# A change to a kernel

A Trainium2 kernel in raw Bass. Each change is traced through the code before it is run; then its result is given, and at the end why.

## The inputs

From the reference program:

~~~python
D_MODEL = 1024
BATCH = 1
SEQ = 128
DEPTH = 2
DEC_BATCH = 1
DEC_SEQ = 128
PAST_LEN = 128
GRID_W = 64
D_CONV = 512
N_HEADS = 8
HEAD_DIM = 64
V_DIM = 2 * HEAD_DIM
ATTN_W = N_HEADS * V_DIM
AXIS_DIM = HEAD_DIM // 2
ROPE_BASE = 10000.0
Q_BLOCK = 128
D_FF = 2816
N_EXPERTS = 8
TOP_K = 2
D_FF_EXPERT = 1408
N_DENSE = (DEPTH + 1) // 2
N_MOE = DEPTH // 2
ALPHA = (2 * DEPTH) ** 0.25
BETA = (8 * DEPTH) ** -0.25
LN_EPS = 1e-5
D_IN = 3 * D_CONV + 3 * ATTN_W + 2 * D_MODEL
IN_SPLITS = [D_CONV, 2 * D_CONV, 3 * D_CONV, 3 * D_CONV + ATTN_W, 3 * D_CONV + 2 * ATTN_W,
             3 * D_CONV + 3 * ATTN_W, 3 * D_CONV + 3 * ATTN_W + D_MODEL]
kernel_name = 'hybrid_diffusion_conv_diffattn_step'
_drawn_inputs = setup_inputs
def setup_inputs(seed: int = 0) -> dict:
    key = jax.random.key(seed)
    ks = iter(jax.random.split(key, 40))
    def nrm(shape, scale):
        return jax.random.normal(next(ks), shape, jnp.float32) * scale
    d = D_MODEL
    return {
        'x_prompt': nrm((BATCH, SEQ, d), 1.0),
        'x_sample': nrm((DEC_BATCH, DEC_SEQ, d), 1.0),
        'cache_k': nrm((DEC_BATCH, DEPTH, N_HEADS, PAST_LEN, V_DIM), 1.0),
        'cache_v': nrm((DEC_BATCH, DEPTH, N_HEADS, PAST_LEN, V_DIM), 1.0),
        'c': nrm((DEC_BATCH, d), 1.0),
        'c_ctx': nrm((d,), 1.0),
        'ln_in_g': 1.0 + nrm((d,), 0.02),
        'ln_in_b': nrm((d,), 0.02),
        'ada_w': nrm((DEPTH, d, 6 * d), 0.5 * d ** -0.5),
        'ada_b': nrm((DEPTH, 6 * d), 0.02),
        'w_in': nrm((DEPTH, d, D_IN), d ** -0.5),
        'conv_w': nrm((DEPTH, 3, D_CONV), 0.5),
        'conv_b': nrm((DEPTH, D_CONV), 0.02),
        'w_conv_out': nrm((DEPTH, D_CONV, d), D_CONV ** -0.5),
        'lam_q1': nrm((DEPTH, HEAD_DIM), 0.1),
        'lam_k1': nrm((DEPTH, HEAD_DIM), 0.1),
        'lam_q2': nrm((DEPTH, HEAD_DIM), 0.1),
        'lam_k2': nrm((DEPTH, HEAD_DIM), 0.1),
        'subln_g': 1.0 + nrm((DEPTH, V_DIM), 0.02),
        'w_attn_out': nrm((DEPTH, ATTN_W, d), ATTN_W ** -0.5),
        'w_out': nrm((DEPTH, d, d), BETA * d ** -0.5),
        'ln1_g': 1.0 + nrm((DEPTH, d), 0.02),
        'ln1_b': nrm((DEPTH, d), 0.02),
        'ln2_g': 1.0 + nrm((DEPTH, d), 0.02),
        'ln2_b': nrm((DEPTH, d), 0.02),
        'ffn_w_gate': nrm((N_DENSE, d, D_FF), d ** -0.5),
        'ffn_w_up': nrm((N_DENSE, d, D_FF), d ** -0.5),
        'ffn_w_down': nrm((N_DENSE, D_FF, d), BETA * D_FF ** -0.5),
        'moe_router': nrm((N_MOE, d, N_EXPERTS), d ** -0.5),
        'moe_w_gate': nrm((N_MOE, N_EXPERTS, d, D_FF_EXPERT), d ** -0.5),
        'moe_w_up': nrm((N_MOE, N_EXPERTS, d, D_FF_EXPERT), d ** -0.5),
        'moe_w_down': nrm((N_MOE, N_EXPERTS, D_FF_EXPERT, d), BETA * D_FF_EXPERT ** -0.5),
    }
def setup_inputs(seed=0):
    import zlib
    import numpy as np
    out = dict(_drawn_inputs(seed))
    spreads = {}
    factors = {'ln_in_b': 2.677,
     'conv_b': 31.312,
     'lam_q1': 7.013,
     'lam_k1': 8.0,
     'lam_q2': 6.765,
     'lam_k2': 8.0,
     'subln_g': 39.687,
     'ln_in_g': 2.774}
    for name, (base, spread) in spreads.items():
        noise = np.random.default_rng([zlib.crc32(name.encode()), seed]).standard_normal(out[name].shape)
        drawn = base * np.exp(spread * noise) if base else spread * noise
        out[name] = __import__('jax').numpy.asarray(drawn.astype(out[name].dtype))
    for name, factor in factors.items():
        out[name] = (out[name] * factor).astype(out[name].dtype)
    return out
~~~

## The kernel

This version passes the check below. Parts that the changes do not touch are left out, as marked.

~~~python
import math
from contextlib import ExitStack
import concourse.bass as bass
from concourse import mybir
F32 = mybir.dt.float32
F32R = mybir.dt.float32r
ALU = mybir.AluOpType
ACT = mybir.ActivationFunctionType
AX_X = mybir.AxisListType.X
P = 128
D = 1024
KD = D // P
T = 128
G = 2
DEPTH = 2
# ... lines 16 to 22 left out
NE = 8
DENSE_PARTS = 2816 // FF
COL = 512
D_IN = 6656
IN_BLOCKS = D_IN // COL
ADA_BLOCKS = 6 * D // COL
QUAD = 4
# ... lines 30 to 33 left out
ALPHA = (2 * DEPTH) ** 0.25
EPS = 1e-5
SCALE = HD ** -0.5
SLOTS = 3
PARTS = 4
UNIT = 1024
DOWN = [(0, 4), (4, 8), (8, 11)]
CHUNKS = len(DOWN)
PER_EXPERT = 2 * CHUNKS + len(DOWN)
JOBS = HEADS * G
IDLE = 8
PASSES = NE + 3
B_GB, B_GC, B_U, B_Q, B_K, B_V, B_GCONV, B_GATTN = 0, 1, 2, 3, 5, 7, 9, 11
# ... lines 47 to 49 left out
def program(nc, a, out):
    with ExitStack() as ctx:
        def sb(name, shape, dt=F32):
            return ctx.enter_context(nc.sbuf_tensor(name, shape, dt))
        def sem(name):
            return ctx.enter_context(nc.semaphore(name))
# ... lines 56 to 67 left out
        ident = sb("ident", [P, P])
# ... lines 69 to 78 left out
        st = sb("st", [P, G, 2, 6])
        mv = sb("mv", [P, G, 2])
        sd = sb("sd", [P, G + 1])
        rstd = sb("rstd", [P, G])
# ... lines 83 to 96 left out
        rs = sb("rs", [P, 8, G])
        one_hot = sb("one_hot", [P, G, NE])
        before = sb("before", [P, P])
# ... lines 100 to 110 left out
        bank = [ctx.enter_context(nc.psum_tensor(f"bank{i}", [P, COL], F32)) for i in range(8)]
        x_rows = nc.dram_tensor("x_rows", [(PASSES + 1) * P, D], F32, kind="Internal").ap()
        gate_rows = nc.dram_tensor("gate_rows", [2 * DEPTH, G, D], F32, kind="Internal").ap()
# ... lines 114 to 117 left out
        gate_bc = [[flat[:, b * 1024:(b + 1) * 1024] for b in bs] for bs in ((B_K, B_K + 1), (B_U, B_GATTN + 1))]
        h = flat[:, B_GCONV * 1024:B_GCONV * 1024 + G * FF].rearrange("p (g f) -> p g f", g=G)
        tokens = flat[:, B_K * 1024:(B_K + 2) * 1024].rearrange("p (g d) -> p g d", g=G)
        slot_no = cache[:, 0, 0, :]
        last_terms = cache[:, 0, 3:3 + 2 * G, :].rearrange("p (i g) t -> p i g t", i=2)
# ... lines 123 to 128 stand in the diff
        p_buf = att[:, 1024:1536].rearrange("p (b k) -> p b k", b=2)
        pT_buf = att[:, 1536:2048].rearrange("p (b k) -> p b k", b=2)
        vec_rows, bias_rows, c_rows = (flat[:, 12288 + i * P:12288 + (i + 1) * P] for i in range(3))
        ln_gb = [flat[:, b * 1024:(b + 2) * 1024].rearrange("p (w d) -> p w d", w=2) for b in (B_GCONV, 0, 0, 0, 0)]
# ... lines 133 to 154 left out
        raw_in = [[sem(f"raw_in{i}_{u}") for u in range(2)] for i in range(SLOTS)]
        hi_done = sem("hi_done")
        lo_done = sem("lo_done")
        parts_free = sem("parts_free")
        in_out0 = sem("in_out0")
        in_out1 = sem("in_out1")
        ld_vec, ld_x, ld_small, ld_lam = sem("ld_vec"), sem("ld_x"), sem("ld_small"), sem("ld_lam")
        ld_c, ld_cache, ld_ln = sem("ld_c"), sem("ld_cache"), sem("ld_ln")
        stored, kv_kept = sem("stored"), sem("kv_kept")
        ident_ok, const_ok = sem("ident_ok"), sem("const_ok")
        pool_s, dve_s, act_s = sem("pool_s"), sem("dve_s"), sem("act_s")
        c_zero, c_t, silu_ok, cond_zero, ada_sum, ada_out = (
            sem(n) for n in ("c_zero", "c_t", "silu_ok", "cond_zero", "ada_sum", "ada_out"))
        vec_t, vec_ok = sem("vec_t"), sem("vec_ok")
        stats_ok, std_ok, nmr_ok, xhat_ok, x_ok = (sem(n) for n in ("stats_ok", "std_ok", "nmr_ok", "xhat_ok", "x_ok"))
        group_out = sem("group_out")
        ada_cols, ada_kept, coef_ok = sem("ada_cols"), sem("ada_kept"), sem("coef_ok")
        xhat_t, mod_act, mod_dve, mod_hi, mod_ok = (sem(n) for n in ("xhat_t", "mod_act", "mod_dve", "mod_hi", "mod_ok"))
        gcu_ok, conv_t, conv_f, conv_hi, conv_ok = (
            sem(n) for n in ("gcu_ok", "conv_t", "conv_f", "conv_hi", "conv_ok"))
        conv_out = sem("conv_out")
        lam_dot, lam_exp, roped = sem("lam_dot"), sem("lam_exp"), sem("roped")
        j_qk, j_qkT, j_s, j_max, j_exp, j_p, j_pT, j_pTc, j_o, j_oc, j_sq = (
            sem(n) for n in ("j_qk", "j_qkT", "j_s", "j_max", "j_exp", "j_p", "j_pT", "j_pTc", "j_o", "j_oc", "j_sq"))
        j_s0 = sem("j_s0")
        osd_ok, on_ok, oT_t, oT_hi, oT_ok = (sem(n) for n in ("osd_ok", "on_ok", "oT_t", "oT_hi", "oT_ok"))
        merged, m_t, m_hi, m_ok = (sem(n) for n in ("merged", "m_t", "m_hi", "m_ok"))
        gate_t, gate_row, gate_kept = sem("gate_t"), sem("gate_row"), sem("gate_kept")
        gate_in = [sem("gate_in0"), sem("gate_in1")]
        g_silu, h_ok, hT_t, hT_hi_ok, hT_ok = (sem(n) for n in ("g_silu", "h_ok", "hT_t", "hT_hi_ok", "hT_ok"))
# ... lines 185 to 190 stand in the diff
        xt_t, xt_ok, mask_ok, pos_mm, plan_ok, rows_ok = (sem(n) for n in ("xt_t", "xt_ok", "mask_ok", "pos_mm", "plan_ok", "rows_ok"))
        rows_zero, x_sent, x_in, gx_t, gx_hi, gx_ok = (sem(n) for n in ("rows_zero", "x_sent", "x_in", "gx_t", "gx_hi", "gx_ok"))
        y_ok, y_sent, y_kept, y_gated = (sem(n) for n in ("y_ok", "y_sent", "y_kept", "y_gated"))
        y_in = [[sem(f"y_in{i}_{g}") for g in range(G)] for i in range(2)]
        idle_zero, r_col, r_max, r_exp = (sem(n) for n in ("idle_zero", "r_col", "r_max", "r_exp"))
# ... lines 196 to 256 left out
        def multiplied(eng, q, s, unit=PARTS - 1):
            eng.wait_ge(parts_free, q * (PARTS * SLOTS) + (PARTS * s + unit + 1 + PARTS))
        block = ctx.enter_context(nc.Block())
        @block.sync
        def _(sp):
# ... lines 262 to 302 left out
            def y_store(p, done):
                sp.wait_ge(y_ok, p * 2 + 2)
                sp.dma_start(y_rows[bass.ds(p * P, P), :], y_slot).then_inc(done, 16)
# ... lines 306 to 325 left out
            last_pass = sp.value_load(plan[0:1, 0:1], min_val=NE - 1, max_val=PASSES - 1)
# ... lines 327 to 330 left out
            for half in range(2):
                for g, done in enumerate((fin_ok, x_ok)):
                    sp.wait_ge(done, 2 * DEPTH * g + half + 1)
                    sp.dma_start(out[g][0][:, half * COL:(half + 1) * COL], x[:, g, half * COL:(half + 1) * COL]).then_inc(stored, 16)
            sp.wait_ge(kv_kept, 64 * DEPTH)
            sp.wait_ge(stored, 16 * 2 * G)
        @block.gpsimd
        def _(pool):
            n_self = [0]
            def then(ins):
                n_self[0] += 1
                ins.then_inc(pool_s, 1)
                pool.wait_ge(pool_s, n_self[0])
# ... lines 344 to 348 left out
            pool.sem_inc(ident_ok, 1)
# ... lines 350 to 354 left out
            pool.sem_inc(const_ok, 1)
# ... lines 356 to 359 left out
            pool.dma_start(bias_rows[0:DEPTH * 6 * KD, :], a["ada_b"].rearrange("l (n p) -> (l n) p", p=P)).then_inc(ld_vec, 16)
# ... lines 361 to 378 left out
            pool.sem_inc(const_ok, 1)
# ... lines 380 to 382 left out
            def load_ln(n):
                g, b = [(a["ln_in_g"], a["ln_in_b"]), (a["ln1_g"][0], a["ln1_b"][0]), (a["ln2_g"][0], a["ln2_b"][0]),
                        (a["ln1_g"][1], a["ln1_b"][1]), (a["ln2_g"][1], a["ln2_b"][1])][n]
                pool.dma_start(ln_gb[n][:, 0, :], g.unsqueeze(0).to_broadcast([P, D])).then_inc(ld_ln, 16)
                pool.dma_start(ln_gb[n][:, 1, :], b.unsqueeze(0).to_broadcast([P, D])).then_inc(ld_ln, 16)
            def make_x(n):
# ... lines 389 to 393 left out
                pool.sem_inc(x_ok, 1)
            for l in range(DEPTH):
# ... lines 396 to 417 left out
                for n in (2 * l, 2 * l + 1):
                    if n % 2:
                        pool.wait_ge(merged, 2 * l + 2)
                    for g in range(G):
                        pool.dma_start(gate_bc[n % 2][g], gate_rows[n, g:g + 1, :].to_broadcast([P, D])).then_inc(gate_in[n % 2], 16)
# ... lines 423 to 438 left out
            pool.wait_ge(ld_ln, 32 * 2 * DEPTH)
            for i in range(2 * G):
                pool.wait_ge(gx_t, i + 2)
                g = i // 2
                then(pool.tensor_tensor(x[:, g, :], x[:, g, :] if i % 2 else xhat[:, g, :], ln_gb[3][:, i % 2, :],
                                        ALU.add if i % 2 else ALU.mult))
            pool.sem_inc(x_ok, 1)
            load_ln(4)
            pool.wait_ge(y_kept, 16)
            pool.wait_ge(rows_go, 1)
            for g in range(G):
# ... lines 450 to 455 stand in the diff
            def then(ins):
                act_n[0] += 1
                ins.then_inc(act_s, 1)
                act.wait_ge(act_s, act_n[0])
            def hi(q, s, units=range(PARTS), kind=FULL):
                for unit in units:
                    at, n = cut(kind, unit)
# ... lines 463 to 466 left out
                    at += half * 2 * UNIT
                    nc.scalar.activation(w_hi[:, unit, 0:n], raw[:, r, at:at + n], ACT.Copy).then_inc(hi_done, 1)
            def ln_std(n, g):
                act.wait_ge(stats_ok, G * n + g + 1)
                nc.scalar.activation(sd[:, g:g + 1], mv[:, g, 1:2], ACT.Sqrt, bias=eps_c[:, 0:1]).then_inc(std_ok, 1)
            def ln_scale(n, g):
# ... lines 473 to 475 left out
                for half in range(2):
                    at = slice(half * COL, (half + 1) * COL)
                    nc.scalar.activation(xhat[:, g, at], x[:, g, at], ACT.Identity, bias=nmr[:, g:g + 1], scale=rstd[:, g:g + 1])\
                        .then_inc(xhat_ok, 1)
            def modulate(n, g):
                act.wait_ge(xhat_t, 2 * (G * n + g) + 1)
                for k in range(4):
                    ins = nc.scalar.activation(modulated[:, g, k, :], bank[4 * g][:, k * T:(k + 1) * T], ACT.Identity,
                                               bias=modB[:, n, k, g:g + 1], scale=modA[:, n, k, g:g + 1])
                ins.then_inc(mod_act, 1)
            def modulated_hi(n, g, half):
# ... lines 487 to 489 left out
                at = slice(4 * half, 4 * half + 4)
                nc.scalar.activation(xT_hi[:, at, g, :], modulated[:, g, at, :], ACT.Copy).then_inc(mod_hi, 1)
# ... lines 492 to 513 left out
            def ada_copy(i):
# ... lines 515 to 517 left out
                nc.scalar.activation(ada_rows[:, ROWS_AT[i], :], bank[ADA][:, :], ACT.Copy).then_inc(ada_out, 1)
            def gates_in_rows(l):
                act.wait_ge(gate_t, l + 1)
                nc.scalar.activation(ada_rows[0:KD, 0, :], bank[0][0:KD, :], ACT.Copy).then_inc(gate_row, 1)
            def expert(q, ec, last):
                for j in range(PER_EXPERT):
# ... lines 524 to 527 left out
                    if j in (2, 4, 6):
                        c = j // 2 - 1
                        k0, k1 = DOWN[c]
                        act.wait_ge(hT_t, ec * CHUNKS + (c + 1))
                        for g in range(G):
                            ins = nc.scalar.activation(hT_hi[:, k0:k1, g, :],
                                                       bank[2 + g][:, 0:(k1 - k0) * T].rearrange("p (k t) -> p k t", t=T),
                                                       ACT.Copy)
# ... lines 536 to 538 left out
                    if j in (0, 2, 4):
                        n = WIDE[j // 2]
                        multiplied(act, q + j // SLOTS, j % SLOTS)
# ... lines 542 to 544 left out
            def gathered(p):
                for i in range(2):
                    act.wait_ge(gx_t, p + 1)
                    nc.scalar.activation(xT_hi[:, 4 * i:4 * i + 4, 0, :], four(bank[i]), ACT.Copy).then_inc(gx_hi, 1)
            def one_pass(q, p, last):
                for j in range(PER_EXPERT):
                    nq, ns, n = q + (j + 1) // SLOTS, (j + 1) % SLOTS, (KINDS + [FULL])[j + 1]
                    ahead = j < PER_EXPERT - 1 or not last
                    if j in (3, 5, 7):
                        c = (j - 3) // 2
                        k0, k1 = DOWN[c]
                        act.wait_ge(hT_t, (p + DENSE_PARTS) * CHUNKS + (c + 1))
                        nc.scalar.activation(hT_hi[:, k0:k1, 0, :], bank[4 + c % 2][:, 0:(k1 - k0) * T].rearrange("p (k t) -> p k t", t=T),
                                             ACT.Copy).then_inc(hT_hi_ok, 1)
                    if ahead:
                        hi(nq, ns, (0, 1), n)
                    if j == 2 and last:
                        act.wait_ge(back_t, 1)
                        nc.scalar.activation(last_selT, bank[5][:, 0:G * P].rearrange("p (g t) -> p g t", g=G), ACT.Copy)\
# ... lines 564 to 588 stand in the diff
                        nc.scalar.activation(h[:, 0, c * COL:c * COL + n], bank[c % 2][:, 0:n], ACT.Silu).then_inc(g_silu, 1)
            act.wait_ge(c_zero, 1)
            act.dma_start(c_rows[0:KD, :], a["c_ctx"].rearrange("(n p) -> n p", p=P)).then_inc(ld_c, 16)
            act.dma_start(c_rows[KD:2 * KD, :], a["c"][0].rearrange("(n p) -> n p", p=P)).then_inc(ld_c, 16)
# ... lines 593 to 596 left out
            at = G * (QUAD - 1)
            nc.scalar.activation(cond_st[:, :, at:at + G], cond[:, :, :].rearrange("p g k -> p k g"), ACT.Copy).then_inc(silu_ok, 1)
# ... lines 599 to 604 left out
            for l in range(DEPTH):
# ... lines 606 to 617 left out
                def evacuated(pos):
                    b, banks = ORDER_IN[pos], in_banks(pos)
                    multiplied(act, *slot(l, pos))
                    if b < B_GCONV:
                        if b == B_V:
                            act.wait_ge(x_ok, 2 * l + 1)
                        nc.scalar.activation(blk(b, 0), banks[0][:, :], ACT.Copy).then_inc(in_out0, 1)
# ... lines 625 to 627 left out
                def conv_part(c):
                    act.wait_ge(conv_f, KC * l + c + 1)
                    nc.scalar.activation(hT_hi[:, c, :, :], conv_res(c), ACT.Copy).then_inc(conv_hi, 1)
                def qk_kept(j):
# ... lines 632 to 635 left out
                    nc.scalar.activation(qkT[:, j % 2, 0:n], bank[QK][:, 0:n], ACT.Copy).then_inc(j_qkT, 1)
# ... lines 637 to 651 left out
                def heads_std(half):
                    act.wait_ge(j_sq, JOBS * l + JOBS // 2 * (half + 1))
                    at = slice(JOBS // 2 * half, JOBS // 2 * (half + 1))
                    nc.scalar.activation(osd[:, at], osq[:, at], ACT.Sqrt, bias=eps_c[:, 0:1], scale=1.0 / VD).then_inc(osd_ok, 1)
                def heads_turned(some):
                    for i in some:
                        act.wait_ge(oT_t, 4 * l + i + 1)
                        k0 = 4 - 4 * (i // 2)
                        nc.scalar.activation(hT_hi[:, k0:k0 + 4, i % 2, :], four(bank[i]), ACT.Copy,
                                             scale=sublng[:, l:l + 1]).then_inc(oT_hi, 1)
# ... lines 662 to 709 left out
                else:
                    act.wait_ge(slot_mm, 1)
                    nc.scalar.activation(slot_no, bank[3][:, P:2 * P], ACT.Copy).then_inc(slot_ok, 1)
# ... lines 713 to 718 left out
                    nc.scalar.activation(rs[:, 2, :], rs[:, 2, :], ACT.Exp).then_inc(r_exp, 1)
                    act.sem_inc(y_sent, 16)
                    for i, picked in enumerate((sel_half, gx_t)):
                        act.wait_ge(picked, 1)
                        nc.scalar.activation(xT_hi[:, 4 * i:4 * i + 4, 0, :], four(bank[i]), ACT.Copy).then_inc(gx_hi, 1)
                    one_pass(q0, 0, False)
                    act.wait_ge(plan_ok, 1)
                    last_pass = act.value_load(plan[0:1, 0:1], min_val=NE - 1, max_val=PASSES - 1)
# ... lines 727 to 732 left out
                    act.wait_ge(rstd_ok, 1)
                    nc.scalar.activation(before[:, :], ident[:, :], ACT.Copy, scale=rstd[:, 0:1]).then_inc(diag_ok, 1)
# ... lines 735 to 738 left out
        def _(dve):
            dve_n = [0]
            V = nc.vector
            def then(ins):
                dve_n[0] += 1
                ins.then_inc(dve_s, 1)
                dve.wait_ge(dve_s, dve_n[0])
            def lo(q, s, units=range(PARTS), kind=FULL):
                for unit in units:
                    at, n = cut(kind, unit)
# ... lines 749 to 753 left out
            def statistics(g):
                for half in range(2):
                    ins = V.bn_stats(st[:, g, half, :], x[:, g, half * COL:(half + 1) * COL])
                then(ins)
                V.bn_aggr(mv[:, g, :], st[:, g, :, :].rearrange("p a b -> p (a b)")).then_inc(stats_ok, 1)
# ... lines 759 to 774 left out
            def modulated_rests(n, g, half):
                dve.wait_ge(mod_hi, 2 * (G * n + g) + half + 1)
                at = slice(4 * half, 4 * half + 4)
                V.tensor_tensor(xT_lo[:, at, g, :], modulated[:, g, at, :], xT_hi[:, at, g, :].bitcast(F32), ALU.subtract)\
                    .then_inc(mod_ok, 1)
            def residual_norm(n, q):
# ... lines 781 to 785 left out
                def added(g, half):
                    at = slice(half * COL, (half + 1) * COL)
# ... lines 788 to 831 left out
            def expert(q, ec, last):
                for j in range(PER_EXPERT):
# ... lines 834 to 837 left out
                    if j in (2, 4, 6):
                        c = j // 2 - 1
                        k0, k1 = DOWN[c]
                        dve.wait_ge(hT_hi_ok, ec * CHUNKS + (c + 1))
# ... lines 842 to 848 left out
                    if j in (1, 3, 5):
                        c, n = j // 2, WIDE[j // 2]
                        multiplied(dve, q + j // SLOTS, j % SLOTS)
                        dve.wait_ge(g_silu, ec * CHUNKS + (c + 1))
# ... lines 853 to 856 left out
            def route():
# ... lines 858 to 873 left out
                dve.sem_inc(mask_ok, 1)
                then(V.tensor_tensor(rs[:, 2, :], rs[:, 1, :], rs[:, 0, :], ALU.subtract))
                dve.sem_inc(r_max, 1)
# ... lines 877 to 889 left out
            def places():
# ... lines 891 to 911 left out
                V.tensor_scalar(row_no[:, :, :], row_f[:, :, :], float(NE * P), None, ALU.add).then_inc(rows_ok, 1)
            def passes():
# ... lines 914 to 916 left out
                for i in range(PASSES - NE):
                    then(V.scalar_tensor_tensor(out=chosen, in0=rank, scalar=float(i), in1=wide[:, 0, NE:2 * NE], op0=ALU.is_equal, op1=ALU.mult))
                    then(V.tensor_tensor_reduce(out=junk, in0=chosen, in1=iota[:, :], scale=1.0, scalar=float(NE), op0=ALU.mult,
                                                op1=ALU.add, accum_out=plan_f[:, NE + i:NE + i + 1]))
                then(V.tensor_copy(plan[:, :], plan_f[:, :]))
                dve.sem_inc(plan_ok, 1)
                then(V.tensor_scalar(off[:, 0:1], plan_f[:, 0:1], -float(P), float(NE * P + 1), ALU.mult, ALU.add))
                then(V.tensor_scalar(last_rel[:, :, :], row_f[:, :, :], off[:, 0:1], None, ALU.add))
            def gathered(p, halves=range(2)):
                for i in halves:
                    dve.wait_ge(gx_hi, p * 2 + (i + 1))
                    V.tensor_tensor(xT_lo[:, 4 * i:4 * i + 4, 0, :], four(bank[i]),
                                    xT_hi[:, 4 * i:4 * i + 4, 0, :].bitcast(F32), ALU.subtract).then_inc(gx_ok, 1)
            def back_selected():
                dve.wait_ge(slot_ok, 1)
                for i in range(2):
                    for g in range(G):
                        ins = V.tensor_scalar(last_terms[:, i, g, :], slot_no, last_rel[:, i, g:g + 1], rs[:, 3 + i, g:g + 1],
                                              ALU.is_equal, ALU.mult)
                then(ins)
                V.tensor_tensor(last_sel, last_terms[:, 0], last_terms[:, 1], ALU.add).then_inc(back_sel, 1)
            def one_pass(q, p, last, between={}):
                for j in range(PER_EXPERT):
                    nq, ns, n = q + (j + 1) // SLOTS, (j + 1) % SLOTS, (KINDS + [FULL])[j + 1]
                    ahead = j < PER_EXPERT - 1 or not last
                    if j in (3, 5, 7):
                        c = (j - 3) // 2
                        k0, k1 = DOWN[c]
                        dve.wait_ge(hT_hi_ok, (p + DENSE_PARTS) * CHUNKS + (c + 1))
                        V.tensor_tensor(hT_lo[:, k0:k1, 0, :], bank[4 + c % 2][:, 0:(k1 - k0) * T].rearrange("p (k t) -> p k t", t=T),
                                        hT_hi[:, k0:k1, 0, :].bitcast(F32), ALU.subtract).then_inc(hT_ok, 1)
                    if ahead:
                        lo(nq, ns, (0, 1), n)
                    if j == 7 and not last:
                        gathered(p + 1)
                    if ahead:
# ... lines 953 to 958 stand in the diff
                        c, n = j // 2, WIDE[j // 2]
                        multiplied(dve, q + j // SLOTS, j % SLOTS)
# ... lines 961 to 998 stand in the diff
                t4 = [rope_t[:, i * 256:(i + 1) * 256].rearrange("p (m c i) -> p m c i", c=2, i=16) for i in range(4)]
                cos = rope[:, 0, :].rearrange("p (c i) -> p c i", c=2).unsqueeze(1).to_broadcast([P, 8, 2, 16])
                sin = rope[:, 1, :].rearrange("p (c i) -> p c i", c=2).unsqueeze(1).to_broadcast([P, 8, 2, 16])
# ... lines 1002 to 1008 left out
            def rotate_sums(b):
                x1, x2, t4, _, _ = rotated(b)
                V.tensor_tensor(x1, t4[0], t4[1], ALU.subtract)
                then(V.tensor_tensor(x2, t4[2], t4[3], ALU.add))
# ... lines 1013 to 1017 left out
            def ada_keep(i, cols):
                b0, b1 = GROUPS[i]
                l, v, at = b0 // ADA_BLOCKS, b0 % ADA_BLOCKS // 2, b0 % QUAD
                bias = biasT[:, 4 * b0:4 * b1].rearrange("p (b c) -> p b c", c=4).unsqueeze(3).to_broadcast([P, b1 - b0, 4, G])
                then(V.tensor_tensor(adaT[:, l, v:v + (b1 - b0) // 2, :, :].rearrange("p v (h c) g -> p (v h) c g", h=2),
                                     cols.rearrange("p (c b g) -> p b c g", b=QUAD, g=G)[:, at:at + b1 - b0], bias, ALU.add))
                dve.sem_inc(ada_kept, 1)
# ... lines 1025 to 1031 left out
            def coefficients(n):
# ... lines 1033 to 1039 left out
                dve.sem_inc(coef_ok, 1)
            coefficients(0)
            for l in range(DEPTH):
# ... lines 1043 to 1056 left out
                def evacuated(pos):
                    b = ORDER_IN[pos]
                    multiplied(dve, *slot(l, pos))
                    if b == B_V:
                        dve.wait_ge(x_ok, 2 * l + 1)
# ... lines 1062 to 1083 left out
                def heads_scaled(half):
                    at = slice(JOBS // 2 * half, JOBS // 2 * (half + 1))
# ... lines 1086 to 1088 left out
                    V.tensor_tensor(o, o, ors[:, at].unsqueeze(2).to_broadcast([P, 8, VD]), ALU.mult).then_inc(on_ok, 1)
                def heads_rests(some):
                    for i in some:
                        dve.wait_ge(oT_hi, 4 * l + i + 1)
                        k0 = 4 - 4 * (i // 2)
                        at = (slice(None), slice(k0, k0 + 4), i % 2, slice(None))
                        V.scalar_tensor_tensor(out=hT_lo[at], in0=four(bank[i]), scalar=sublng[:, l:l + 1],
                                               in1=hT_hi[at].bitcast(F32), op0=ALU.mult, op1=ALU.subtract).then_inc(oT_ok, 1)
# ... lines 1097 to 1103 left out
                def difference(j):
# ... lines 1105 to 1109 left out
                    V.scalar_tensor_tensor(out=p_buf[:, y, 0:n], in0=e_buf[:, y, 1, 0:n], scalar=rsum[:, r, 1:2],
                                           in1=e_buf[:, y, 0, 0:n], op0=ALU.mult, op1=ALU.add).then_inc(j_p, 1)
# ... lines 1112 to 1117 left out
                for tick in range(1, TICKS + 1):
                    pos, unit = divmod(tick - 1, PARTS)
                    if tick == 3:
# ... lines 1121 to 1123 left out
                        for i in range(2):
                            ins = V.tensor_tensor_reduce(out=lamv[:, 2 * i, :], in0=lamv[:, 2 * i, :], in1=lamv[:, 2 * i + 1, :],
                                                         scale=1.0, scalar=0.0, op0=ALU.mult, op1=ALU.add,
# ... lines 1127 to 1150 left out
                    if unit == 3 and pos - 1 in ROTATED:
                        rotate_sums(ORDER_IN[pos - 1])
                        dve.sem_inc(roped, 1)
                    if tick == GCU_AT:
# ... lines 1155 to 1157 left out
                        dve.sem_inc(gcu_ok, 1)
# ... lines 1159 to 1177 left out
                def merge(half):
# ... lines 1179 to 1182 left out
                    V.tensor_tensor(work[:, B_GCONV + half, :], work[:, B_GCONV + half, :], work[:, B_GATTN + half, :], ALU.add)\
                        .then_inc(merged, 1)
                def merged_rests(some):
                    for i in some:
                        dve.wait_ge(m_hi, 4 * l + i + 1)
                        at = (slice(None), slice(4 * (i // 2), 4 * (i // 2) + 4), i % 2, slice(None))
                        V.tensor_tensor(xT_lo[at], four(bank[i]), xT_hi[at].bitcast(F32), ALU.subtract).then_inc(m_ok, 1)
# ... lines 1190 to 1205 left out
                else:
# ... lines 1207 to 1211 left out
                    gathered(0, (1,))
                    lo(q0, 0, (3,))
                    one_pass(q0, 0, False, {2: passes, 4: gates})
                    last_pass = dve.value_load(plan[0:1, 0:1], min_val=NE - 1, max_val=PASSES - 1)
# ... lines 1216 to 1222 stand in the diff
                pe.matmul(o, hi, wh, start=start, stop=False)
                pe.matmul(o, lo, wh, start=False, stop=False)
                return pe.matmul(o, hi, wl, start=False, stop=stop)
            def unit_ready(q, s, unit):
# ... lines 1227 to 1229 left out
            def idle_products(n, b=2):
                for i in range(n):
                    ins = pe.matmul(bank[b][:, :], idle[:, 0:P], idle[:, :], start=i == 0, stop=i == n - 1)
                return ins
# ... lines 1234 to 1307 left out
            def expert(q, ec, start, last, norm):
                def transpose_h(c):
                    k0, k1 = DOWN[c]
                    pe.wait_ge(h_ok, ec * CHUNKS + (c + 1))
# ... lines 1312 to 1316 left out
                for j in range(2 * CHUNKS):
                    jq, js, c = q + j // SLOTS, j % SLOTS, j // 2
                    n = WIDE[c]
                    if j % 2 == 0:
                        if c:
                            pe.wait_ge(g_silu, ec * CHUNKS + c)
# ... lines 1323 to 1330 left out
                    else:
                        if c:
                            pe.wait_ge(hT_ok, ec * CHUNKS + c)
# ... lines 1334 to 1337 left out
                for d, (k0, k1) in enumerate(DOWN):
                    if d == 2:
                        pe.wait_ge(hT_ok, ec * CHUNKS + CHUNKS)
# ... lines 1341 to 1347 left out
            def gather(p):
                pe.wait_ge(x_in, p * 16)
                for k in range(KD):
                    ins = pe.transpose(bank[k // 4][:, (k % 4) * T:(k % 4 + 1) * T], x_slot[:, k * P:(k + 1) * P], ident[:, :])
                ins.then_inc(gx_t, 1)
            def one_pass(q, p, first, last):
                hc = (p + DENSE_PARTS) * CHUNKS
                def transpose_h(c):
                    k0, k1 = DOWN[c]
                    pe.wait_ge(h_ok, hc + (c + 1))
                    for k in range(k0, k1):
                        ins = pe.transpose(bank[4 + c % 2][:, (k - k0) * T:(k - k0 + 1) * T], h[:, 0, k * P:(k + 1) * P], ident[:, :])
                    ins.then_inc(hT_t, 1)
                for j in range(2 * CHUNKS):
# ... lines 1362 to 1374 left out
                    if j == 1 and last:
                        pe.wait_ge(back_sel, 1)
                        pe.wait_ge(hT_ok, hc)
                        for g in range(G):
                            ins = pe.transpose(bank[5][:, g * P:(g + 1) * P], last_sel[:, g, :], ident[:, :])
                        ins.then_inc(back_t, 1)
                    if j == 4 and last:
                        pe.wait_ge(back_ok, 1)
                    if j in (2, 4):
# ... lines 1384 to 1389 stand in the diff
                    for unit in rows(q + j // SLOTS, j % SLOTS, [bank[6:8]], hT_hi, hT_lo, k0, k1, d == 0, d == CHUNKS - 1):
                        pass
                    if d == 0:
                        transpose_h(CHUNKS - 1)
                        if not last:
                            pe.wait_ge(g_silu, hc + CHUNKS)
                            gather(p + 1)
            ACC = [bank[4:6], bank[6:8]]
            pe.sem_inc(parts_free, PARTS)
            pe.wait_ge(ident_ok, 1)
            pe.wait_ge(ld_c, 32)
            pe.transpose(bank[7][:, 0:P], c_rows, ident[:, :]).then_inc(c_t, 1)
            pe.wait_ge(silu_ok, 2)
            def ada_half(h):
# ... lines 1404 to 1409 left out
                at = G * (QUAD - 1 - v)
                for j in range(4):
                    c0 = 2 * seat_half * UNIT + j * COL
                    ins = pe.matmul(bank[ADA][32 * j:32 * j + 32, :], cond_st[:, 4 * half + j, at:at + 32], raw[:, r, c0:c0 + COL],
# ... lines 1414 to 1425 left out
            pe.transpose(bank[6][:, P:2 * P], bias_rows, ident[:, :]).then_inc(vec_t, 1)
# ... lines 1427 to 1434 left out
            for l in range(DEPTH):
# ... lines 1436 to 1564 left out
                if l:
                    pe.matmul(bank[3][:, P:2 * P], all_ones[:, :], before[:, :], start=True, stop=False)
                    pe.matmul(bank[3][:, P:2 * P], all_ones[:, :], ident[:, :], start=False, stop=True).then_inc(slot_mm, 1)
# ... lines 1568 to 1572 left out
                else:
# ... lines 1574 to 1593 left out
                    idle_products(IDLE, 0)
# ... lines 1595 to 1604 left out
                    idle_products(3, 0)
# ... lines 1606 to 1614 left out
                    one_pass(q0, 0, True, False)
                    pe.wait_ge(plan_ok, 1)
                    last_pass = pe.value_load(plan[0:1, 0:1], min_val=NE - 1, max_val=PASSES - 1)
                    with pe.Fori(1, last_pass) as p:
# ... lines 1619 to 1640 stand in the diff
        "conv_w", "conv_b", "w_conv_out", "lam_q1", "lam_k1", "lam_q2", "lam_k2", "subln_g", "w_attn_out", "w_out",
        "ln1_g", "ln1_b", "ln2_g", "ln2_b", "ffn_w_gate", "ffn_w_up", "ffn_w_down", "moe_router", "moe_w_gate",
        "moe_w_up", "moe_w_down"]
_OUTS = [(1, T, D), (1, T, D), (1, DEPTH, HEADS, T, VD), (1, DEPTH, HEADS, T, VD)]
# ... lines 1645 to 1666 left out
~~~

## The check

Each version is built for the chip and then run in the instruction-level simulator with its race detector on. The run must end, and the outputs must be finite and agree with the reference within bounds. A version can fail by a data race, a semaphore race, a deadlock, NaN or inf, wrong values, a read of memory that it has not written, or a refusal by the build. The simulator fills memory that was never written with NaN and refuses most reads of bytes that still belong to an earlier tile.

## Change 1, to the kernel above

~~~diff
--- before.py
+++ after.py
@@ -123,6 +123,7 @@
         last_sel, last_selT = cache[:, 1, 0:G, :], cache[:, 1, G:2 * G, :]
         first_sel = cache[:, 0, 1:1 + G, :]
         x_slot, y_slot = tokens[:, 0, :], tokens[:, 1, :]
+        last_y = [y_slot, h[:, 1, 0:2 * COL]]
         best_y = [flat[:, b * 1024:(b + 2) * 1024].rearrange("p (g d) -> p g d", g=G) for b in (B_Q, B_V)]
         att = flat[:, B_GATTN * 1024:(B_GATTN + 2) * 1024]
         e_buf = att[:, 0:1024].rearrange("p (b s k) -> p b s k", b=2, s=2)
@@ -185,6 +186,7 @@
         sel_ok, sel_half = sem("sel_ok"), sem("sel_half")
         back_sel, back_t, back_ok, rows_summed, back_mm = (
             sem(n) for n in ("back_sel", "back_t", "back_ok", "rows_summed", "back_mm"))
+        x_scaled, rows_added, last_gated = sem("x_scaled"), sem("rows_added"), sem("last_gated")
         slot_mm, slot_ok = sem("slot_mm"), sem("slot_ok")
         scaled_ok, rstd_ok, diag_ok, fin_mm, fin_ok = (sem(n) for n in ("scaled_ok", "rstd_ok", "diag_ok", "fin_mm", "fin_ok"))
         rows_go = sem("rows_go")
@@ -450,6 +452,12 @@
                 for i in range(2):
                     pool.indirect_dma_start(best_y[i][:, g, :], None, y_rows,
                                             bass.IndirectOffsetOnAxis(ap=row_no[:, i, g:g + 1], axis=0)).then_inc(y_in[i][g], 16)
+            pool.wait_ge(gate_in[1], 16 * G * 2)
+            for g in range(G):
+                pool.wait_ge(rows_summed, g + 1)
+                then(pool.tensor_tensor(best_y[0][:, g, :], best_y[0][:, g, :], gate_bc[1][g], ALU.mult))
+                pool.wait_ge(x_scaled, g + 1)
+                pool.tensor_tensor(x[:, g, :], x[:, g, :], best_y[0][:, g, :], ALU.add).then_inc(rows_added, 1)
         @block.scalar
         def _(act):
             act_n = [0]
@@ -564,25 +572,26 @@
                             .then_inc(back_ok, 1)
                     if j == 7 and not last:
                         gathered(p + 1)
-                    if j == 8:
-                        if last:
-                            act.wait_ge(y_kept, 16)
-                        else:
-                            act.wait_ge(y_sent, p * 16 + 16)
+                    if j == 8 and not last:
+                        act.wait_ge(y_sent, p * 16 + 16)
                         multiplied(act, q + j // SLOTS, j % SLOTS, 1)
                         nc.scalar.activation(y_slot[:, 0:COL], bank[6][:, :], ACT.Copy).then_inc(y_ok, 1)
                     if ahead:
                         hi(nq, ns, (2, 3), n)
-                    if j == 7 and last:
-                        for g in range(G):
-                            act.wait_ge(y_in[0][g], 16)
-                            nc.scalar.activation(best_y[0][:, g, :], best_y[0][:, g, :], ACT.Copy, scale=rs[:, 3, g:g + 1])\
-                                .then_inc(y_gated, 1)
-                    if j == 8:
+                    if j in (5, 6) and last:
+                        g = j - 5
+                        act.wait_ge(y_in[0][g], 16)
+                        nc.scalar.activation(best_y[0][:, g, :], best_y[0][:, g, :], ACT.Copy, scale=rs[:, 3, g:g + 1])\
+                            .then_inc(y_gated, 1)
+                    if j == 8 and not last:
                         multiplied(act, q + j // SLOTS, j % SLOTS)
                         nc.scalar.activation(y_slot[:, COL:2 * COL], bank[7][:, :], ACT.Copy).then_inc(y_ok, 1)
-                    if j == 4 and last:
+                    if j == 1 and last:
                         act.sem_inc(rows_go, 1)
+                    if j in (3, 4) and last:
+                        g = j - 3
+                        act.wait_ge(x_ok, 4)
+                        nc.scalar.activation(x[:, g, :], x[:, g, :], ACT.Copy, scale=ALPHA).then_inc(x_scaled, 1)
                     if j in (0, 2, 4):
                         c, n = j // 2, WIDE[j // 2]
                         multiplied(act, q + j // SLOTS, j % SLOTS)
@@ -953,6 +962,21 @@
                         lo(nq, ns, (2, 3), n)
                     if j == 0 and last:
                         back_selected()
+                    if j in (5, 6) and last:
+                        g = j - 5
+                        dve.wait_ge(y_in[1][g], 16)
+                        dve.wait_ge(y_gated, g + 1)
+                        V.scalar_tensor_tensor(out=best_y[0][:, g, :], in0=best_y[1][:, g, :], scalar=rs[:, 4, g:g + 1],
+                                               in1=best_y[0][:, g, :], op0=ALU.mult, op1=ALU.add).then_inc(rows_summed, 1)
+                    if j == 8 and last:
+                        dve.wait_ge(y_kept, 16)
+                        dve.wait_ge(gate_in[1], 16 * G * 2)
+                        for half in range(2):
+                            at = slice(half * COL, (half + 1) * COL)
+                            multiplied(dve, q + j // SLOTS, j % SLOTS, 2 * half + 1)
+                            for g in range(G):
+                                V.tensor_tensor(last_y[g][:, at], bank[6 + half][:, :], gate_bc[1][g][:, at], ALU.mult)\
+                                    .then_inc(last_gated, 1)
                     if j in between:
                         between[j]()
                     if j in (1, 3, 5):
@@ -961,38 +985,32 @@
                         dve.wait_ge(g_silu, (p + DENSE_PARTS) * CHUNKS + (c + 1))
                         hc = h[:, 0, c * COL:c * COL + n]
                         V.tensor_tensor(hc, hc, bank[2 + c % 2][:, 0:n], ALU.mult).then_inc(h_ok, 1)
-            def expert_residual_norm(n):
-                dve.wait_ge(gate_in[n % 2], 16 * G * (n // 2 + 1))
-                dve.wait_ge(x_ok, n + 1)
-                for g in range(G):
-                    dve.wait_ge(y_in[1][g], 16)
-                    dve.wait_ge(y_gated, g + 1)
-                    V.scalar_tensor_tensor(out=best_y[0][:, g, :], in0=best_y[1][:, g, :], scalar=rs[:, 4, g:g + 1],
-                                           in1=best_y[0][:, g, :], op0=ALU.mult, op1=ALU.add).then_inc(rows_summed, 1)
+            def expert_residual_norm():
+                gamma, beta = ln_gb[2 * DEPTH][:, 0, :], ln_gb[2 * DEPTH][:, 1, :]
+                halves = [slice(half * COL, (half + 1) * COL) for half in range(2)]
+                def inverse(g):
+                    dve.wait_ge(std_ok, G * 2 * DEPTH + g + 1)
+                    return V.reciprocal(rstd[:, g:g + 1], sd[:, g:g + 1])
+                def centred(g, half):
+                    return V.scalar_tensor_tensor(out=x[:, g, halves[half]], in0=bank[2 * g + half][:, :], scalar=mv[:, g, 0:1],
+                                                  in1=gamma[:, halves[half]], op0=ALU.subtract, op1=ALU.mult)
                 for g in range(G):
                     for half in range(2):
                         dve.wait_ge(back_mm, 2 * g + half + 1)
-                        at = slice(half * COL, (half + 1) * COL)
-                        ins = V.tensor_tensor(gate_bc[n % 2][g][:, at], bank[2 * g + half][:, :], gate_bc[n % 2][g][:, at], ALU.mult)
+                        ins = V.bn_stats(st[:, g, half, :], bank[2 * g + half][:, :])
+                        if g == 1 and half == 0:
+                            inverse(0).then_inc(rstd_ok, 1)
                     then(ins)
-                    then(V.scalar_tensor_tensor(out=x[:, g, :], in0=x[:, g, :], scalar=ALPHA, in1=gate_bc[n % 2][g],
-                                                op0=ALU.mult, op1=ALU.add))
-                    statistics(g)
+                    V.bn_aggr(mv[:, g, :], st[:, g, :, :].rearrange("p a b -> p (a b)")).then_inc(stats_ok, 1)
                 dve.wait_ge(ld_ln, 32 * (2 * DEPTH + 1))
-                for g in range(G):
-                    dve.wait_ge(std_ok, G * (n + 1) + g + 1)
-                    ins = V.reciprocal(rstd[:, g:g + 1], sd[:, g:g + 1])
-                    if g == 0:
-                        ins.then_inc(rstd_ok, 1)
-                    then(V.scalar_tensor_tensor(out=x[:, g, :], in0=x[:, g, :], scalar=mv[:, g, 0:1], in1=ln_gb[2 * DEPTH][:, 0, :],
-                                                op0=ALU.subtract, op1=ALU.mult))
-                    if g == 0:
-                        dve.sem_inc(scaled_ok, 1)
-                        continue
-                    for half in range(2):
-                        at = slice(half * COL, (half + 1) * COL)
-                        V.scalar_tensor_tensor(out=x[:, g, at], in0=x[:, g, at], scalar=rstd[:, g:g + 1], in1=ln_gb[2 * DEPTH][:, 1, at],
-                                               op0=ALU.mult, op1=ALU.add).then_inc(x_ok, 1)
+                for half in range(2):
+                    centred(0, half).then_inc(scaled_ok, 1)
+                centred(1, 0)
+                then(centred(1, 1))
+                then(inverse(1))
+                for half in range(2):
+                    V.scalar_tensor_tensor(out=x[:, 1, halves[half]], in0=x[:, 1, halves[half]], scalar=rstd[:, 1:2],
+                                           in1=beta[:, halves[half]], op0=ALU.mult, op1=ALU.add).then_inc(x_ok, 1)
             def rotated(b):
                 v = blk(b, 1).rearrange("p (m c h i) -> p m c h i", c=2, h=2, i=16)
                 x1, x2 = v[:, :, :, 0, :], v[:, :, :, 1, :]
@@ -1216,7 +1234,7 @@
                     with dve.Fori(1, last_pass) as p:
                         one_pass(p * Q_EXPERT + q0, p, False)
                     one_pass(last_pass * Q_EXPERT + q0, last_pass, True)
-                    expert_residual_norm(3)
+                    expert_residual_norm()
         @block.tensor
         def _(pe):
             def mm3(o, hi, lo, wh, wl, start, stop):
@@ -1384,6 +1402,12 @@
                         transpose_h(c - 1)
                 for d, (k0, k1) in enumerate(DOWN):
                     j = 2 * CHUNKS + d
+                    if d == CHUNKS - 1 and last:
+                        for g in range(G):
+                            pe.wait_ge(rows_added, g + 1)
+                            for half in range(2):
+                                pe.matmul(bank[2 * g + half][:, :], ident[:, :], x[:, g, half * COL:(half + 1) * COL],
+                                          start=True, stop=False)
                     pe.wait_ge(hT_ok, hc + (d + 1))
                     if d == 0 and not first:
                         pe.wait_ge(y_ok, p * 2)
@@ -1619,22 +1643,17 @@
                         one_pass(p * Q_EXPERT + q0, p, False, False)
                     one_pass(last_pass * Q_EXPERT + q0, last_pass, False, True)
                     for g in range(G):
-                        pe.wait_ge(rows_summed, g + 1)
                         for half in range(2):
-                            o = bank[2 * g + half][:, :]
-                            pe.matmul(o, ident[:, :], best_y[0][:, g, half * COL:(half + 1) * COL], start=True, stop=False)
-                            if g == 0:
-                                pe.wait_ge(y_ok, last_pass * 2 + (half + 1))
-                            pe.matmul(o, last_selT[:, g, :], y_slot[:, half * COL:(half + 1) * COL], start=False, stop=True)\
-                                .then_inc(back_mm, 1)
+                            pe.wait_ge(last_gated, 2 * half + g + 1)
+                            pe.matmul(bank[2 * g + half][:, :], last_selT[:, g, :], last_y[g][:, half * COL:(half + 1) * COL],
+                                      start=False, stop=True).then_inc(back_mm, 1)
                     pe.wait_ge(ld_ln, 32 * (2 * DEPTH + 1))
                     for half in range(2):
                         pe.matmul(bank[4 + half][:, :], all_ones[0:1, :], ln_gb[2 * DEPTH][0:1, 1, half * COL:(half + 1) * COL],
                                   start=True, stop=False)
-                    idle_products(16, 6)
                     pe.wait_ge(diag_ok, 1)
-                    pe.wait_ge(scaled_ok, 1)
                     for half in range(2):
+                        pe.wait_ge(scaled_ok, half + 1)
                         pe.matmul(bank[4 + half][:, :], before[:, :], x[:, 0, half * COL:(half + 1) * COL], start=False, stop=True)\
                             .then_inc(fin_mm, 1)
 _INS = ["x_prompt", "x_sample", "cache_k", "cache_v", "c", "c_ctx", "ln_in_g", "ln_in_b", "ada_w", "ada_b", "w_in",
~~~

### Trace

1. Hunks in order.
- `last_y` names `y_slot` and `h[:, 1, 0:1024]`.
- New semaphores `x_scaled`, `rows_added`, `last_gated`.
- Pool: gates `best_y[0]` by `gate_bc[1]`, then adds it into `x`.
- ACT `one_pass`: the last pass no longer writes `y_slot` or raises `y_ok`; the `y_in[0]` scaling moves from j=7 to j=5 and 6; `rows_go` moves from j=4 to j=1; `x` is scaled by ALPHA at j=3 and 4.
- DVE `one_pass`: the row sum moves to j=5 and 6; at j=8 banks 6 and 7 times gate go to `last_y`.
- DVE `expert_residual_norm`: statistics come straight from banks 0 to 3; `centred` writes `x`; waits are rearranged.
- PE: identity matmuls of `x` open banks 0 to 3 before d=2; selection matmuls close them; `idle_products(16, 6)` goes; the `scaled_ok` wait is per half.

2. Addresses of `last_y`. `h` starts at 9·1024 = 9216; its second row starts at 9216+1408 = 10624, so `last_y[1]` covers 10624 to 11648. `gate_bc[1]` is 2048..3072 and 12288..13312, `best_y` is 3072..5120 and 7168..9216, `tokens` is 5120..7168, and `ln_gb[4]` is 0..2048. None overlap. The expert passes printed use `h[:, 0]` only. Both rows of `last_y` are fully written by DVE before PE reads them.

3. Is `y_slot` free when DVE writes it? `dve.wait_ge(y_kept, 16)` takes over the wait that ACT had. PE's earlier `y_ok` wait at d=0 is `p * 2`, met by two increments from each of passes 0 to last−1. The removed increments fed only the removed `last_pass * 2 + (half + 1)` wait among the printed lines.

4. Semaphore counts. `gate_in[1]` gets 32 from n=1 and 32 from n=3; `16 * G * 2` is 64. `last_gated` goes half 0: g0→1, g1→2; half 1: g0→3, g1→4. PE waits `2 * half + g + 1`: 1, 3, 2, 4, each the matching product. DVE's completions are in queue order, so the counts name the right tiles.

5. Pool's chain. `rows_summed` g+1 follows DVE's sum; Pool's product is waited by `then`; `x_scaled` g+1 follows ACT at j=3+g, itself after `x_ok` 4. The add raises `rows_added`, and PE waits g+1 before reading `x[:, g]`. All operands are SBUF, so Pool's lack of PSUM access is respected. No Pool core reads another core's fresh bytes, and the waited `then` covers the product anyway.

6. Can the early waits close a cycle? ACT at j=1 raises `rows_go`; Pool then gathers once `y_kept` is 16; ACT waits `y_in[0][0]` at j=5, after its `hi` work for job 6. DVE at j=5 waits `y_in[1][0]` and `y_gated` 1, given by ACT at j=5. PE waits `rows_added` 2 only before job 8; ACT j=6 and DVE j=6 need PE products of earlier jobs only. The SP lines that place the store behind `y_kept` among weight loads are left out, so its position cannot be tested; nothing printed closes a cycle.

7. Banks 0 to 3 at PE d=2. Their last readers are the Silu and product of c=2 (banks 0, 2) and c=1 (banks 1, 3). `transpose_h(CHUNKS - 1)` at d=0 waited `h_ok` hc+3, which follows both. The start flag clears these banks only; d=2 then writes banks 6 and 7. The closing matmuls add with `start=False` and no transpose enters banks 0 to 3 meanwhile.

8. DVE reading bank 6 after unit 1 while PE writes bank 7: different banks, and unit 1 was the same threshold ACT used for its read of bank 6. Each product has one PSUM input.

9. Values. The bank holds ALPHA·x + gate·rows + sel·(gate·y). Gate varies by column, the selection acts on rows, so gating first is equivalent. The statistics of that sum match the old residual.

10. `expert_residual_norm`, by hand. g=0: back_mm 1, `bn_stats`; back_mm 2, `bn_stats`, `then`; `bn_aggr` into `mv[:, 0]`, `stats_ok` 9. g=1: back_mm 3, `bn_stats`, then `inverse(0)` waits `std_ok` 9. ACT's `ln_std` waits `stats_ok` 9 and reads `mv[:, 0, 1:2]`, so std_ok 9 proves that the g=0 aggregate landed. Then back_mm 4, `bn_stats`, `then`, and `bn_aggr` into `mv[:, 1]` with `stats_ok` 10.

11. Who orders the reads of `mv[:, 1, 0:1]`? After that last `bn_aggr` DVE executes `dve.wait_ge(ld_ln, 160)`, a DMA count that says nothing of that `bn_aggr`. Then come `centred(0, 0)` and `centred(0, 1)`, which raise `scaled_ok` with no DVE wait, and `centred(1, 0)`, taking `scalar=mv[:, 1, 0:1]`. `then(centred(1, 1))` waits only afterwards; `inverse(1)`, carrying `std_ok` 10, comes after that. The removed code had `dve.wait_ge(std_ok, G * (n + 1) + g + 1)` ahead of each mean subtraction, which ordered this pair. Nothing replaced it for g=1.

12. Does queue order close it? The Trainium skill's VectorE page says that a same-engine read after write is not made safe by DRAIN, and that a [P,1] statistic used as the next op's scalar is read stale. It also says that one intervening op removes that stale read on silicon, and here two stand between. That concerns measured values; the page also says AWS's compiler wants a semaphore for such a pair. The kernel waits through `then` at comparable places. An ordering checker finds no semaphore edge from `bn_aggr(1)` to `centred(1, 0)`.

13. The other dependencies there: `x[:, 1]` written by `centred` is covered by `then`; `rstd[:, 1:2]` by `then(inverse(1))`; `x` overwritten after PE's identity reads is covered by `back_mm`; `x[:, 0]` halves for PE by `scaled_ok` 1 and 2. Banks 4 and 5 for the beta matmuls: PE waited `hT_ok` hc+3 and `back_ok`.

14. Weighing. Counts, addresses, bank use and arithmetic close. What is open is `mv[:, 1, 0:1]`, written by `bn_aggr` and read by both `centred` calls for g=1 on VectorE with no wait between that covers the write, on every schedule. The forecast is a data race report; the remaining doubt is whether the two intervening instructions satisfy the detector, with the unseen SP order a smaller one.

Verdict before the run: it fails with a data race (chance of passing: 30 in 100).

### Result

The version failed with a data race.

~~~text
RaceCondition: Single-core race (core 0)
READ(mv) without proper synchronization with prior op WRITE(mv) which is DVE instruction #1222, but this READ is only synchronized with DVE instructions through #1221.
Prior Instruction I-4935 : DVE BNStatsAggregate wait:S[dve_s]>=261 out=[dt.float32@mv_set+2:[[4, 128], [1, 2]]] in=[dt.float32@st_set+12:[[24, 128], [1, 12]]]  update:S[stats_ok]++1
Current Instruction I-4939 : DVE TensorScalarPtr out=[dt.float32@x_set+1024:[[2048, 128], [1, 512]]] in=[dt.float32@bank2_set:[[512, 128], [1, 512]], dt.float32@mv_set+2:[[4, 128], [1, 1]], dt.float32@work_set:[[13312, 128], [1, 512]]] op0=AluOpType.subtract reverse0=False op1=AluOpType.mult reverse1=False apply_transpose=False is_tensor_scalar_addr=False is_scalar_tensor_tensor=True is_tensor_tensor_scan=False negate_second_output=False 
~~~

## Trying a fix

Step 11 found it: I-4935 is the g=1 `bn_aggr`, DVE instruction #1222, and I-4939 is `centred(1, 0)` on `bank2`, reading `mv+2` while ordered only through #1221. The repair must supply a wait on that aggregate's own `stats_ok` increment, the tenth, before the read.

~~~diff
--- before.py
+++ after.py
@@ -1006,4 +1006,5 @@
                 for half in range(2):
                     centred(0, half).then_inc(scaled_ok, 1)
+                dve.wait_ge(stats_ok, G * 2 * DEPTH + 2)
                 centred(1, 0)
                 then(centred(1, 1))
~~~

`stats_ok` reaches 10 only when the g=1 aggregate completes, and the wait stands after it in DVE's own queue, so it orders the read and cannot deadlock. Both `centred` calls for g=1 are covered; those for g=0 already follow `std_ok` 9. The count matches the one behind `std_ok` 10. What remains is a later fault in the final products or values, which the stopped run never reached. Chance of passing: 88 in 100.

The patched version passed the check.

The run confirms that the added wait closes the reported pair and that no later fault or wrong value shows in the simulator; the patched version was not run on a chip. It cures the fault with the one order that the pair lacks. `centred(1, 0)` may no longer start before the g=1 aggregate completes. The `scaled_ok` increments precede the wait, and `inverse(1)` keeps its later `std_ok` wait. The try's word "must" is too strong: a wait for `std_ok` 10 before `centred(1, 0)`, as the removed code had, would also order the pair, because `ln_std` raises it only after `stats_ok` 10.

## Why change 1 failed

A same-engine read after write on VectorE needs a wait that covers the write, or an explicit drain, between the two; the check applies this rule. The Trainium skill's VectorE page agrees that DRAIN is no fence, but says that one intervening DVE op removed the stale read. Two 512-column ops intervene here, so on that measurement a chip would likely read the right mean; not run. Before the change, the `std_ok` wait for each g stood ahead of its mean subtraction.

The trace in hindsight. Step 11 decided it, and it holds: it finds the unordered pair and names the removed wait. Step 10 holds too and shows why g=0 is safe. The first run settles the doubt raised in step 12 and kept in step 14: the two intervening instructions do not satisfy the detector. The patched version, differing by one wait, shows in the simulator that the unseen SP order of step 6 closes no cycle and that no second race stands behind the first. Step 6 rested on left-out lines for the store, and step 2 took `FF` as 1408 although its line is not printed.

To carry over. When a rewrite moves a cross-engine wait such as `std_ok` later, check whether it was also the only thing ordering a same-engine statistic before its use as a [P,1] scalar; a wait on a DMA that does not itself follow the write, or instructions in between, give the race detector no such order.
